# A change to a kernel

A Trainium2 kernel in raw Bass. Each change is traced through the code before it is run; then its result is given, and at the end why.

## The inputs

From the reference program:

~~~python
D_MODEL = 1024
BATCH = 1
SEQ = 512
DEPTH = 1
ATT_PATTERNS = ((128, 1), (512, 4), (2048, 16))
ATT_GROUPS = len(ATT_PATTERNS)
ATT_HEADS = 8
ATT_HEAD_DIM = 64
ATT_WIDTH = ATT_HEADS * ATT_HEAD_DIM
ATT_BLOCK = 128
RWKV_WIDTH = D_MODEL
RWKV_HEAD_DIM = 64
RWKV_HEADS = RWKV_WIDTH // RWKV_HEAD_DIM
DECAY_LORA = 64
AAA_LORA = 64
GATE_LORA = 160
D_FF = 2816
CONV_WIDTH = 3
N_BRANCHES = 2
ATT_IN = ATT_GROUPS * 3 * ATT_WIDTH
RWKV_IN = 3 * RWKV_WIDTH + DECAY_LORA + AAA_LORA + GATE_LORA
GATE_IN = N_BRANCHES * D_MODEL
N_IN = ATT_IN + RWKV_IN + GATE_IN
RMS_EPS = 1e-6
GN_EPS = 64e-5
CHUNK = 64
Q_BLOCK = 128
MLA_HEADS = 8
MLA_NOPE = 64
MLA_ROPE = 32
MLA_QK = MLA_NOPE + MLA_ROPE
MLA_V = 64
Q_LORA = 256
KV_LORA = 128
ROPE_BASE = 10000.0
CA_HEADS = 8
CA_HEAD_DIM = 64
LEFT_CHUNKS = 8
BAND = (LEFT_CHUNKS + 1) * CHUNK
MAX_REL = 256
MLA_WIDTH = MLA_HEADS * MLA_V
CA_WIDTH = CA_HEADS * CA_HEAD_DIM
N_GROUPS = 4
EXPERTS_PER_GROUP = 8
TOP_K = 2
EXPERT_FF = 256
def setup_inputs(seed=0):
    out = dict(first_inputs(seed))
    for name, value in second_inputs(seed + 1).items():
        if name != "x":
            out[name + "_2"] = value
    return out
def setup_inputs(seed=0):
    import zlib
    import numpy as np
    out = dict(_drawn_inputs(seed))
    spreads = {}
    factors = {'norm1_w': 2.967,
     'b_gate': 4.536,
     'w2': 7.34,
     'a0': 4.233,
     'k_k': 4.53,
     'k_a': 3.9,
     'lnx_w': 4.505,
     'lnx_b': 7.19,
     'conv_b': 3.769,
     'g_mix_2': 4.79,
     'g_q_2': 8.0,
     'g_kv_2': 8.0,
     'b_rg_2': 18.691,
     'b_re_2': 17.972,
     'g_final_2': 7.793,
     'g_ffn_2': 5.404}
    for name, (base, spread) in spreads.items():
        noise = np.random.default_rng([zlib.crc32(name.encode()), seed]).standard_normal(out[name].shape)
        drawn = base * np.exp(spread * noise) if base else spread * noise
        out[name] = __import__('jax').numpy.asarray(drawn.astype(out[name].dtype))
    for name, factor in factors.items():
        out[name] = (out[name] * factor).astype(out[name].dtype)
    return out
~~~

## The kernel

This version passes the check below. Parts that the changes do not touch are left out, as marked.

~~~python
from contextlib import ExitStack
import numpy as np
import concourse.bass as bass
from concourse import mybir
F32 = mybir.dt.float32
F32R = mybir.dt.float32r
I32 = mybir.dt.int32
ACT = mybir.ActivationFunctionType
ALU = mybir.AluOpType
AX = mybir.AxisListType
P = 128
T = 512
D = 1024
KT = D // P
R = 4
SLOT = 2048
# ... lines 17 to 23 left out
SLOTS = 64
# ... lines 25 to 94 left out
def job_made(quad, name, part):
    return quad * NJOBS + JOB_AT[name, part] + 1
def job_bank(name, part):
    return 4 + 2 * (JOB_AT[name, part] % 2)
def job_emptied(quad, i):
    engine = JOBS[i][2]
    return engine, quad * PER_QUAD[engine] + sum(who == engine for _, _, who in JOBS[:i + 1])
class Link:
    def __init__(self, eng, sem):
        self.eng, self.sem, self.n, self.off = eng, sem, 0, 0
# ... lines 105 to 110 left out
def build(nc, a, stop=99):
    with ExitStack() as ctx:
# ... lines 113 to 116 left out
        def sem(name):
            return ctx.enter_context(nc.semaphore(name))
# ... lines 119 to 124 left out
        arena = sb("arena", [P, 37888])
        ps = ctx.enter_context(nc.psum_tensor("ps", [P, 8, 512], F32))
        def area(at, *dims):
            n = int(np.prod(dims))
            v = arena[:, at:at + n]
            if len(dims) == 1:
                return v
            if len(dims) == 2:
                return v.rearrange("p (a b) -> p a b", b=dims[1])
            return v.rearrange("p (a b c) -> p a b c", b=dims[1], c=dims[2])
# ... lines 135 to 208 left out
        H3_PIECES = [(hT[:, k, :], H3_HIGH[:, k, :], H_LOW[:, k, :]) for k in range(KT)]
        OB_PIECES = [(OB[:, k, :], OB_HIGH[:, k, :], OB_LOW[:, k, :]) for k in range(4)]
        M2_PIECES = [(merged2[:, k, :], M2_HIGH[:, k, :], M2_LOW[:, k, :]) for k in range(KT)]
        PIECE_AT = {"OA": 0, "H3": 4, "OB": 12, "M2": 16}
        def out_weight(i):
            m = FIRST["mla_out"] + 4 + i
            size = SLOT // 2 if i < 4 or (i < 12 and i % 2 == 1) else SLOT
            high = OUT_W_HIGH[i % 2 + (2 if i >= 4 else 0)]
            return m, high[:, 0:size], ring[:, m % R, 0:size], W_LOW[:, m % R, 0:size]
        H4_HIGH, H4_LOW = [rounded("h4_" + n, offset_of["arena"] + at * 4, KT, T) for n, at in (("high", 6656), ("low", 10752))]
        IN2_W_HIGH = [rounded(f"in2_w_high_{i}", offset_of["arena"] + at * 4, SLOT)[:, :] for i, at in enumerate((14848, 28672))]
        def in2_weight(i):
            m = FIRST["in2"] + i
            size = SLOT // 2 if i == 2 else SLOT
            return m, IN2_W_HIGH[i % 2][:, 0:size], ring[:, m % R, 0:size], W_LOW[:, m % R, 0:size]
        H2T = area(4096, 4, D)
        H2_HIGH = rounded("h2_high", offset_of["hT"], 4, D)
        H2_LOW = rounded("h2_low", offset_of["arena"] + 4096 * 4, 4, D)
        PICKS = rounded("picks", offset_of["arena"] + 10240 * 4, 2, 4, 2 * SLOTS)
        XE = area(8192, 2, 8, 2 * SLOTS)
        SG, MH, MHT = area(11264, 256), area(11520, 256), area(11776, 2, 2 * SLOTS)
        YO = area(12288, 2, D)
        WR, BRT = area(12288, KT, 36), area(12576, 36)
        RL, LOGITS = area(12672, 4, 36), area(8192, T)
        rt_ = [area(12832 + 160 * i, 160) for i in range(12)]
        C2S = small[:, 88:96]
        mod2 = small[:, 96:144]
        rt_e = area(14880, 20)
        MCON = area(14912, 224)
# ... lines 238 to 244 stand in the diff
        EXPERT_W = [ring[:, (FIRST["moe"] + i) % R, :] for i in range(R)] + [area(28672 + i * SLOT, SLOT) for i in range(2)]
        SECOND_W = [area(at + i * SLOT, SLOT) for at, count in ((16384, 4), (32768, 2)) for i in range(count)]
        EPSC, GNC, ZERO, ONE, ZSINK = [small[:, i:i + 1] for i in range(5)]
        NM, DEN = [small[:, at:at + 4].rearrange("p (a b) -> p a b", b=2) for at in (6, 10)]
        RD = small[:, 14:16]
        PK = small[:, 144:160].rearrange("p (a b c) -> p a b c", b=2, c=4)
        OMU, OKA, GAIN = small[:, 20:47], small[:, 48:56], small[:, 56:64]
        PLS = [small[:, 64:72], small[:, 72:80]]
        ZERO8 = small[:, 80:88]
        RSTD = sb("rstd", [P, T])[:, :]
        full = [sem(f"full{i}") for i in range(R)]
        half_done = sem("half_done")
        freed = {"A": sem("freed_by_act"), "D": sem("freed_by_dve")}
        act_link, dve_link, pool_link = sem("act_link"), sem("dve_link"), sem("pool_link")
        got_const, got_x, got_lora, got_g2, got_masks, got_x1 = [sem(n) for n in (
            "got_const", "got_x", "got_lora", "got_g2", "got_masks", "got_x1")]
        squared, summed, rooted, normed = sem("squared"), sem("summed"), sem("rooted"), sem("normed")
        first_full = [sem(f"first_block_loaded_{i}") for i in range(8 - FIRST_ON_PE)]
        first_summed, first_columned, first_scaled = sem("first_summed"), sem("first_columns_made"), sem("first_scaled")
        consts_made, columned = sem("consts_made"), sem("columns_made")
        ada_full, ada_used = [sem("ada_even_loaded"), sem("ada_odd_loaded")], sem("ada_used")
        scaled = sem("scaled")
        logged = sem("logarithm_made")
        lora_ready = sem("lora_ready")
        made = sem("made")
        emptA, emptD = sem("emptied_by_act"), sem("emptied_by_dve")
        chan, cum, decay, maskp = sem("chan_ready"), sem("cum_ready"), sem("decay_ready"), sem("masked_by_pool")
        stepped, state_ready = sem("stepped"), sem("state_ready")
        y_made, mean_made, var_made, g_made = sem("y_made"), sem("mean_made"), sem("var_made"), sem("g_made")
        y_added, centred, y_sq, y_root, y_final = [sem(n) for n in (
            "y_added", "centred", "y_squared", "y_rooted", "y_final")]
        wo_high, wo_low, merged_high, merged_low = [sem(n) for n in (
            "w_o_high_made", "w_o_low_made", "merged_high_made", "merged_low_made")]
        out_w_high, out_w_low, piece_high, piece_low = [sem(n) for n in (
            "out_weights_high", "out_weights_low", "piece_high_made", "piece_low_made")]
        in2_w_high, in2_w_low, h4_high = [sem(n) for n in ("in2_weights_high", "in2_weights_low", "h4_high_made")]
        gate_ready, lat_gate = sem("gate_ready"), sem("latent_gate_ready")
        scored, masked, peaked, probbed, turned, turnedS, weighed, outed, diag_made = [sem(n) for n in (
            "scored", "masked", "peaked", "probbed", "turned", "turned_copied", "weighed", "outed", "diagonal_made")]
        squares_added = sem("squares_added")
        ADDED_AT = {1: 0, 2: KT - 1, 4: 2 * (KT - 1)}
        norm_scaled, norm_applied = sem("norm_scaled"), sem("norm_applied")
        SCALED_AT, APPLIED_AT = {1: 0, 3: 8, 4: 16}, {1: 0, 2: 8, 3: 16, 4: 24}
        h_high, w_high, w_low = [sem(n) for n in ("h_high_made", "weights_high_made", "weights_low_made")]
        h1_high, h1_low, w_split, w1_high = [sem(n) for n in ("h1_high_made", "h1_low_made", "weights_split", "weights_cast")]
        convd, silud, hidd = sem("conv_scaled"), sem("silu_ready"), sem("hidden_ready")
        silu_c, got_bias, got_pos, got_router = sem("silu_c"), sem("got_bias"), sem("got_positions"), sem("got_router")
        bias_row, bias_out = sem("bias_row"), sem("bias_out")
        lat_sq, lat_sum, lat_root, lat_ready = [sem("latent_" + n) for n in ("squared", "summed", "rooted", "ready")]
        angled, rotated, band_ready = sem("angled"), sem("sines"), sem("band_ready")
        h2_high, h2_low = sem("h2_high_made"), sem("h2_low_made")
        logits_copied, logits_turned = sem("logits_copied"), sem("logits_turned")
        routed, route_exp, h2_made, h2_ready, selected, ranked, counted, rounds_ready, indexed = [sem(n) for n in (
            "logits_made", "route_exp", "h2_made", "h2_ready", "selected", "ranked", "counted", "rounds_ready", "indexed")]
        gu_done, down_made, placed, gathered, xe_ready, silu_m, mhid = [sem(n) for n in (
            "gate_up_done", "down_made", "placed", "gathered", "tokens_ready", "moe_silu", "moe_hidden")]
        expert_full = [sem("expert_" + n) for n in ("gate_even", "gate_odd", "up_even", "up_odd", "down_even", "down_odd")]
        second_full = [sem("second_" + n) for n in ("gate_even", "gate_odd", "up_even", "up_odd", "down_even", "down_odd")]
        hid_turned, hid_ready = sem("moe_hidden_turned"), sem("moe_hidden_ready")
# ... lines 304 to 309 stand in the diff
        out_scaled = sem("out_scaled")
        stored = sem("stored")
        HALVES = {"lora": (0, 3), "rkv": (0, 24), "rw_out": (8, 8), "qk": (12, 12), "v": (6, 6),
                  "at_gate": (8, 0), "at_out": (0, 8), "w_o": (0, 8), "up": (0, 44), "down": (0, 8),
                  "in2": (9, 8), "lat2": (14, 14), "mla_out": (8, 8), "band_out": (8, 8),
                  "w_out2": (0, 8), "moe": (0, 8)}
        BEFORE, na, nd = {}, 0, 0
        for ph, _k in PHASES:
            BEFORE[ph] = {"A": na, "D": nd}
            x_, y_ = HALVES.get(ph, (0, 0))
            na, nd = na + x_, nd + y_
        def full_value(m):
            up0, up1 = FIRST["up"], FIRST["up"] + 22
            ups = sum(1 for x in range(up0, min(m, up1 - 1) + 1) if x % R == m % R)
            return 16 * (m // R + 1 + ups)
        def drain_psum(pe, phase):
            for e in "AD":
                if BEFORE[phase][e]:
                    pe.wait_ge(freed[e], BEFORE[phase][e])
        def bc(v, n):
            return v.unsqueeze(2).broadcast_to([v.shape[0], v.shape[1], n])
        def rep(v, n):
            return v.unsqueeze(1).broadcast_to([v.shape[0], n, v.shape[1]])
        def chunks(v):
            return v.rearrange("p (c k) -> p c k", k=C)
        def chunks2(v):
            return v.rearrange("p s (c k) -> p s c k", k=C)
        def rep2(v):
            return v.unsqueeze(1).unsqueeze(1).broadcast_to([P, 2, 4, C])
# ... lines 339 to 343 left out
        def parts1(pair, i):
            qt, hp = pair
# ... lines 346 to 361 left out
        def parts_mla(pair, i):
            qt, hp = pair
# ... lines 364 to 368 left out
        def parts_band(pair, i):
            qt, hp = pair
# ... lines 371 to 382 left out
        def _(sp):
            for src, dst in ((a["consts"][:, 0:CONST_AT["near"][0]], const[:]), (a["cols"], cols[:])):
                sp.dma_start(dst, src).then_inc(got_const, 16)
            xv = a["x"].rearrange("(k p) t -> p k t", p=P)
            n = [0]
            def load(src, parts=P):
                m = n[0]
                n[0] += 1
                if m >= R:
                    sp.wait_ge(half_done, 2 * (m - R) + 2)
                size = src.shape[1] * src.shape[2]
                dst = ring[0:parts, m % R, 0:size].rearrange("p (k c) -> p k c", c=src.shape[2])
                sp.dma_start(dst, src).then_inc(full[m % R], 16)
            def wcols(w, c0, nc_=256):
                return w.rearrange("(k p) c -> p k c", p=P)[:, :, c0:c0 + nc_]
            def load_summed(i):
                sp.dma_start(FIRST_W[i], wcols(a["w_ada"], (FIRST_ON_PE + i) * 256)).then_inc(first_full[i], 16)
# ... lines 400 to 402 left out
            sp.dma_start(x_in, xv).then_inc(got_x, 16)
            for i in range(FIRST_ON_PE, len(FIRST_W)):
                load_summed(i)
            sp.dma_start(W2A2[0:64, :], a["w2"]).then_inc(got_lora, 16)
            sp.dma_start(W2A2[64:128, :], a["a2"]).then_inc(got_lora, 16)
            def load_ada(step):
                for i in ADA_STEPS[step]:
                    if i >= 2:
                        sp.wait_ge(ada_used, i - 1)
                    name, j = ("w_ada", 8 + i // 2) if i < 32 else ("w_ada_2", (i - 32) // 2)
                    rows = a[name].rearrange("(k p) c -> p k c", p=P)[:, i % 2 * 4:i % 2 * 4 + 4]
                    sp.dma_start(ADA_TILE[i % 2], rows[:, :, j * 256:j * 256 + 256]).then_inc(ada_full[i % 2], 16)
# ... lines 415 to 426 left out
            sp.wait_ge(made, 4 * NJOBS)
            sp.wait_ge(emptD, 4 * PER_QUAD["D"])
            sp.wait_ge(emptA, 4 * PER_QUAD["A"])
            sp.dma_start(G2[:, 0, :], a["g2"][0:128, :]).then_inc(got_g2, 16)
            sp.dma_start(G2[0:32, 1, :], a["g2"][128:160, :]).then_inc(got_g2, 16)
# ... lines 432 to 439 left out
            for i, c0 in enumerate(AFTER):
                load_ada(20 + i)
                load(wcols(a["w_in"], c0))
                if i == 3:
                    sp.wait_ge(half_done, 2 * FIRST["qk"])
                    sp.dma_start(masks, a["consts"][:, CONST_AT["near"][0]:CONST_AT["near"][0] + 1792]).then_inc(got_masks, 16)
# ... lines 446 to 449 left out
            for g in range(4):
                load(wcols(a["w_o"], g * 256))
                if g == 0:
                    sp.wait_ge(scored, SCORED[len(pairs)])
                    sp.dma_start(xT, xv).then_inc(got_x1, 16)
            upv = a["w_up"].rearrange("(k p) (g c) -> p g k c", p=P, g=2)
            first = n[0]
            def up_load(m, j):
                for g in range(2):
                    dst = ring[:, m % R, :].rearrange("p (g k c) -> p g k c", g=2, c=P)[:, g]
                    sp.dma_start(dst, upv[:, g, :, j]).then_inc(full[m % R], 8 * 2)
            with sp.Fori(0, 5) as i:
                for j in range(R):
                    m = first + j
                    sp.wait_ge(half_done, i * (2 * R) + (2 * (m - R) + 2))
                    up_load(m, bass.ds(i * (R * P) + j * P, P))
            for j in range(20, 22):
                m = first + j
                sp.wait_ge(half_done, 2 * (m - R) + 2)
                up_load(m, bass.ds(j * P, P))
# ... lines 470 to 485 left out
            for c in range(2):
                load(wcols(a["w_uv_2"], c * 256))
            for g in range(4):
                load(wcols(a["w_in_2"], 1952 + g * 256))
            for g in range(4):
                load(wcols(a["w_oa_2"], g * 256))
            for g in range(4):
                load(wcols(a["w_in_2"], 1952 + D + g * 256))
                load(wcols(a["w_ob_2"], g * 256))
            for g in range(4):
                load(wcols(a["w_out_2"], g * 256))
            if stop < 6:
                return
            gv = a["w_gate_2"].rearrange("e (p k) f -> p e k f", p=P)
            uv = a["w_up_2"].rearrange("e (p k) f -> p e k f", p=P)
            wd = a["w_down_2"].rearrange("e (k p) d -> p e k d", p=P)
            PARTS = ((0, gv, 256), (1, uv, 256), (2, wd, D))
            def expert_load(dst, w, c_, expert, signal):
                sp.dma_start(dst.rearrange("p (k c) -> p k c", c=c_),
                             w[:, expert].rearrange("p e k c -> p (e k) c")).then_inc(signal, 16)
            for part, w, c_ in PARTS:
                for e in range(2):
                    sp.wait_ge(half_done, 2 * (n[0] - R) + 2 * min(2 * part + e, R - 1) + 2)
                    expert_load(EXPERT_W[2 * part + e], w, c_, bass.ds(e, 1), expert_full[2 * part + e])
            for part, w, c_ in PARTS:
                for e in range(2):
                    expert_load(SECOND_W[2 * part + e], w, c_, bass.ds(2 + e, 1), second_full[2 * part + e])
            for part, w, c_ in PARTS:
                sp.wait_ge(*((gu_done, 3), (gu_done, 4), (down_made, 2))[part])
# ... lines 515 to 533 stand in the diff
                sp.dma_start(outv[:, k:k + 2], hT[:, k:k + 2]).then_inc(stored, 16)
            sp.wait_ge(stored, 16 * 4)
        @block.tensor
        def _(pe):
            n = [0]
            def slot():
                m = n[0]
                n[0] += 1
                pe.wait_ge(full[m % R], full_value(m))
                return m
            def half(m, hf, bank, rhs, width=P, kts=KT, out=None, start=True, stop=True, inc=1, cols_=256, slot_=None):
                w = ring[:, m % R, 0:kts * cols_].rearrange("p (k c) -> p k c", c=cols_)
                dst = ps[0:width, bank, :] if out is None else out
                for k in range(kts):
                    mm = pe.matmul(dst, w[:, k, hf * P:hf * P + width], rhs(k),
                                   start=(start and k == 0), stop=(stop and k == kts - 1))
                mm.then_inc(half_done, inc)
            def wait_bank(phase, hh, who):
                cnt = who(hh)
                if cnt:
                    pe.wait_ge(freed[cnt[0]], cnt[1])
            pe.wait_ge(got_const, 32)
            def norm_sum(k_norm, first=0, last=KT):
                for k in range(first, last):
                    pe.wait_ge(squared, KT * k_norm + k + 1)
                    mm = pe.matmul(ps[:, 6, :], ones, hT[:, k, :], start=(k == 0), stop=(k == KT - 1))
                if last == KT:
                    mm.then_inc(summed, 1)
            def norm_total(k_norm):
# ... lines 563 to 1110 left out
            rounds = pe.value_load(NRD[0:1, 0:1].bitcast(I32), min_val=1, max_val=T // SLOTS)
# ... lines 1112 to 1123 left out
            def expert_pair(pair, j, weights, full_, loaded):
                pe.wait_ge(xe_ready, pair * 2 + 2)
                for part in range(2):
                    for k in range(KT):
                        for e in range(2):
                            if k == 0:
                                pe.wait_ge(full_[2 * part + e], loaded)
                            w = weights[2 * part + e].rearrange("p (k c) -> p k c", c=256)
                            mm = pe.matmul(ps[e * SLOTS:(e + 1) * SLOTS, 2 + part, 0:256],
                                           XE[:, j, k, e * SLOTS:(e + 1) * SLOTS], w[:, k, :],
                                           start=(k == 0), stop=(k == KT - 1))
                    mm.then_inc(gu_done, 1)
                gather(pair * 2 + 4, 1 - j, 0)
                gather(pair * 2 + 4, 1 - j, 1)
                pe.wait_ge(mhid, pair + 1)
                for f in range(2):
                    mm = pe.transpose(ps[:, 6, f * P:f * P + P], MH[:, f * P:f * P + P], ident)
                mm.then_inc(hid_turned, 1)
                pe.wait_ge(hid_ready, pair + 1)
                pe.wait_ge(copied["A"], pair + 1)
                pe.wait_ge(copied["D"], pair + 1)
                for e in range(2):
                    pe.wait_ge(full_[4 + e], loaded)
                for c in range(2):
                    for f in range(2):
                        for e in range(2):
                            w = weights[4 + e].rearrange("p (k c) -> p k c", c=D)
                            mm = pe.matmul(ps[e * SLOTS:(e + 1) * SLOTS, 4 + c, :], MHT[:, f, e * SLOTS:(e + 1) * SLOTS],
                                           w[:, f, c * 512:c * 512 + 512], start=(f == 0), stop=(f == 1))
                mm.then_inc(down_made, 1)
# ... lines 1154 to 1163 stand in the diff
                        mm.then_inc(mix_turned, 1)
            pe.wait_ge(freed["D"], BEFORE["moe"]["D"] + 1)
            norm_sum(5)
        @block.scalar
        def _(act):
            lg = Link(act, logged)
            act.wait_ge(got_const, 32)
            def norm_square(k, ready, value):
                act.wait_ge(ready, value)
                act.activation(hT[:, k, :], xT[:, k, :], ACT.Square).then_inc(squared, 1)
            def norm_apply(k_norm, gains, shifts):
                for k in range(KT):
                    act.wait_ge(norm_scaled, SCALED_AT[k_norm] + k + 1)
                    act.activation(hT[:, k, :], hT[:, k, :], ACT.Identity, scale=gains[:, k:k + 1],
                                   bias=shifts[:, k:k + 1]).then_inc(norm_applied, 1)
            def norm_root(k_norm):
                act.preload_act_table_set("natural_log_exp_and_others")
                act.wait_ge(summed, k_norm + 1)
                lg.done(act.activation(RSTD, ps[:, 6, :], ACT.Ln, scale=1.0 / D, bias=EPSC))
                act.activation(RSTD, RSTD, ACT.Exp, scale=-0.5, bias=ZERO).then_inc(rooted, 1)
            act.wait_ge(consts_made, 1)
            act.wait_ge(got_x, 16)
            for k in range(KT):
                act.activation(hT[:, k, :], x_in[:, k, :], ACT.Square).then_inc(squared, 1)
            norm_root(0)
            for k in range(KT):
                act.wait_ge(first_scaled, k + 1)
                act.activation(hT[:, k, :], hT[:, k, :], ACT.Identity, bias=mod[:, k:k + 1]).then_inc(normed, 1)
            if stop < 1:
                return
            act.wait_ge(got_lora, 32)
            for i, (dst, rows) in enumerate(((LOW, P), (GLO, P), (GLO2, 32))):
                act.wait_ge(half_done, 2 * FIRST["lora"] + (1, 2, 4)[i])
                act.activation(dst[0:rows], ps[0:rows, i, :], ACT.Identity,
                               scale=OMU[0:rows, 24 + i:25 + i], bias=ZERO[0:rows]).then_inc(scaled, 1)
# ... lines 1199 to 1204 left out
            act.activation(ZSINK, ZERO, ACT.Copy).then_inc(lora_ready, 1)
# ... lines 1206 to 1214 left out
            for q in range(4):
# ... lines 1216 to 1225 left out
                def scale_own(i):
# ... lines 1227 to 1229 left out
                    act.activation(tmp[hf][part], ps[:, (q * 6 + i) % 4, :], ACT.Identity,
                                   scale=OMU[:, o:o + 1], bias=ZERO).then_inc(scaled, 1)
# ... lines 1232 to 1241 left out
                for s in range(2):
                    act.wait_ge(emptD, job_emptied(q, JOB_AT["ssq", s])[1])
                    lg.done(act.activation(tmp[s][10], tmp[s][10], ACT.Ln, bias=ZERO))
                    act.activation(tmp[s][10], tmp[s][10], ACT.Exp, scale=-0.5, bias=ZERO).then_inc(decay, 1)
# ... lines 1246 to 1266 left out
            def y_roots(j):
# ... lines 1268 to 1272 left out
                act.activation(rs, rs, ACT.Exp, scale=-0.5, bias=ZERO).then_inc(y_root, 1)
# ... lines 1274 to 1331 left out
            def out_weight_high(i):
                if i >= 16:
                    return
                m, high, full_, _ = out_weight(i)
# ... lines 1336 to 1338 left out
                act.activation(high, full_, ACT.Copy).then_inc(out_w_high, 1)
# ... lines 1340 to 1432 left out
            def up_col(tap, g, jj, cb):
                base = (COL_AT["conv_w"] + tap * 44 if tap < 3 else COL_AT["conv_b"]) + g * FT
                i = cb(jj)
                return cols[:, base + i:base + i + 1] if isinstance(i, int) else cols[:, bass.ds(i + base, 1)]
# ... lines 1437 to 1462 left out
            def in2_weight_high(i):
                if i >= 9:
                    return
                m, high, full_, _ = in2_weight(i)
# ... lines 1467 to 1469 left out
                act.activation(high, full_, ACT.Copy).then_inc(in2_w_high, 1)
# ... lines 1471 to 1483 left out
            act.activation(ANG[:, 0:2, :], ANG[:, 0:2, :], ACT.Sin, bias=ZERO).then_inc(rotated, 1)
# ... lines 1485 to 1504 left out
            act.activation(LRT, LRT, ACT.Exp, scale=-0.5, bias=ZERO).then_inc(lat_root, 2)
# ... lines 1506 to 1516 left out
            for g in range(4):
                for i in range(2 * g, 2 * g + 2):
                    act.activation(LAT_GATE[i], LAT_GATE[i], ACT.Sigmoid, bias=ZERO).then_inc(lat_gate, 1)
# ... lines 1520 to 1525 left out
            for g in range(4):
                for hf in range(2):
# ... lines 1528 to 1533 left out
                    act.activation(gate2[:, i % 2, :], ps[:, i % 2, :], ACT.Sigmoid, bias=ZERO).then_inc(freed["A"], 1)
# ... lines 1535 to 1556 left out
            for hf in range(2):
                for tt in range(4):
                    act.activation(H2_HIGH[:, tt, hf * 512:hf * 512 + 512], H2T[:, tt, hf * 512:hf * 512 + 512],
                                   ACT.Copy).then_inc(h2_high, 1)
            act.activation(SINK[:, 0:1], ZERO, ACT.Copy).then_inc(copied["A"], 1)
            for b in range(2):
                act.activation(SINK[:, 2 + b:3 + b], ZERO, ACT.Copy).then_inc(y_stored[b], 16)
            act.wait_ge(rounds_ready, 1)
            rounds = act.value_load(NRD[0:1, 0:1].bitcast(I32), min_val=1, max_val=T // SLOTS)
            ybuf = a["y_scratch"].rearrange("(e t) d -> t e d", t=2 * SLOTS)
            def tokens(value, par, hf):
                act.wait_ge(gathered, value)
                act.activation(XE[:, par, 4 * hf:4 * hf + 4].rearrange("p k s -> p (k s)"), ps[:, hf, :],
                               ACT.Copy).then_inc(xe_ready, 1)
            tokens(1, 0, 0)
            tokens(2, 0, 1)
            with act.Fori(0, rounds) as r:
                with act.Fori(0, 8) as i:
                    for j in range(2):
                        pair = r * 16 + i * 2 + j
                        act.wait_ge(gu_done, pair * 2 + 3)
                        act.activation(SG, ps[:, 2, 0:256], ACT.Silu).then_inc(silu_m, 1)
                        tokens(pair * 2 + 3, 1 - j, 0)
                        tokens(pair * 2 + 4, 1 - j, 1)
                        act.wait_ge(down_made, pair + 2)
                        act.wait_ge(y_stored[j], r * 128 + i * 16 + 16)
                        act.activation(YO[:, j, 0:512], ps[:, 4, :], ACT.Copy).then_inc(copied["A"], 1)
                        act.wait_ge(copied["A"], pair + 2)
                        act.wait_ge(copied["D"], pair + 2)
# ... lines 1586 to 1592 stand in the diff
        @block.gpsimd
        def _(pool):
            if stop < 1:
                return
            for q in range(4):
                for li, b in enumerate(LEVELS):
                    for g in range(2):
                        if li == 0:
                            pool.wait_ge(made, job_made(q, "akT", g))
                            pool.wait_ge(emptD, job_emptied(q, JOB_AT["abT", g])[1])
                        elif li == 1:
                            pool.wait_ge(made, job_made(q, "rkT", g))
                        else:
                            pool.wait_ge(made, job_made(q, f"y{LEVELS[li - 2]}", g))
                        pool.tensor_tensor(chunks2(work(6 if li % 2 == 0 else 8, g)), chunks2(work(5, g)),
                                           rep2(cst(f"level{b}")), ALU.mult).then_inc(maskp, 1)
            def weights_low(j, value):
                pool.wait_ge(w_high, value)
                slot_ = (FIRST["up"] + j) % R
                pool.tensor_tensor(W_LOW[:, slot_, :], ring[:, slot_, :], W_HIGH[:, j % 2, :].bitcast(F32), ALU.subtract).then_inc(w_low, 1)
            for j in range(2):
                weights_low(j, j + 1)
            with pool.Fori(0, 5) as i:
                for j in range(2, 2 + R):
                    weights_low(j, i * R + (j + 1))
            for d in range(12):
                slot_, size = (FIRST["down"] + d) % R, (2048, 2048, 1536)[d % 3]
                pool.wait_ge(w_high, 22 + d + 1)
                pool.tensor_tensor(W_LOW[:, slot_, 0:size], ring[:, slot_, 0:size], W_HIGH[:, d % 2, 0:size].bitcast(F32),
# ... lines 1622 to 1634 left out
            pool.dma_start(BT, bass.AP(a["bias_scratch"].tensor, 127, [[639, P], [P * 640, 8], [1, T]])).then_inc(got_bias, 16)
# ... lines 1636 to 1644 left out
            rounds = pool.value_load(NRD[0:1, 0:1].bitcast(I32), min_val=1, max_val=T // SLOTS)
            with pool.Fori(0, rounds) as r:
# ... lines 1647 to 1649 left out
                pool.tensor_tensor(SINK[:, 10:11], ZERO, ZERO, ALU.add).then_inc(round_held, 1)
                for tt in range(4):
                    for w in range(2):
                        pool.indirect_dma_start(GY[:, 2 * tt + w, :], None, a["y_scratch"],
                                                bass.IndirectOffsetOnAxis(ap=IDX[:, 2 * tt + w:2 * tt + w + 1], axis=0)).then_inc(fetched[tt], 16)
                pool.wait_ge(round_held, r + 1)
        @block.vector
        def _(dve):
            lk = Link(dve, dve_link)
            tt, ts, stt = dve.tensor_tensor, dve.tensor_scalar, dve.scalar_tensor_tensor
            lk(dve.memset(EPSC, EPS))
            lk(dve.memset(GNC, GN_EPS))
            dve.memset(ZERO, 0.0).then_inc(dve_link, 1)
# ... lines 1663 to 1665 left out
            lk.done(ts(OMU, col("mu", 0, 27), -1.0, 1.0, ALU.mult, ALU.add))
            ts(OKA, col("k_a", 0, 8), -1.0, 1.0, ALU.mult, ALU.add).then_inc(consts_made, 1)
            def add_rows(j, w, c, first):
                if first and j >= 5:
                    dve.wait_ge(columned, j - 4)
                for k in range(len(c)):
                    if first and k == 0:
                        ins = ts(ACC[:, j % 5, :], w[:, 0, :], c[0], None, ALU.mult)
# ... lines 1674 to 1686 left out
            def gain(m, which, w):
                lk.done(ts(GAIN, m[:, which * 24 + 8:which * 24 + 16], 1.0, None, ALU.add))
# ... lines 1689 to 1693 left out
            for i, w in enumerate(FIRST_W):
                dve.wait_ge(first_full[i], 16)
                lk.done(ts(FIRST_SUM[:, i, :], w[:, 0, :], col("c", 0), None, ALU.mult))
# ... lines 1697 to 1734 left out
            for q in range(4):
# ... lines 1736 to 1745 left out
                for s in range(2):
# ... lines 1747 to 1749 left out
                    lk.done(ts(t_[9], t_[1], col("k_k", 2 * q + s), None, ALU.mult))
                    tt(t_[10], t_[9], t_[9], ALU.mult).then_inc(chan, 1)
                for s in range(2):
                    made_wait(q, "ssq", s)
                    ts(tmp[s][10], ps[:, job_bank("ssq", s), :], 1e-24, None, ALU.max).then_inc(emptD, 1)
                    add_previous(2 + s)
                for s in range(2):
# ... lines 1757 to 1760 left out
                    lk.done(ts(t_[10], t_[4], col("k_a", j), OKA[:, j:j + 1], ALU.mult, ALU.add))
# ... lines 1762 to 1869 left out
            def out_weight_low(i):
                if i >= 16:
                    return
                _, high, full_, low = out_weight(i)
                dve.wait_ge(out_w_high, i + 1)
                tt(low, full_, high.bitcast(F32), ALU.subtract).then_inc(out_w_low, 1)
# ... lines 1876 to 1880 left out
            def attend(u0, parts_of, prob, OT, split_beside=False):
                def peaks(i):
# ... lines 1883 to 1896 left out
                    ts(NM[:, i % 2, :], peak, -pt["scale"], None, ALU.mult).then_inc(peaked, 1)
# ... lines 1898 to 1972 left out
            def up_slot(jj, cb, lbase):
# ... lines 1974 to 1985 left out
                high, low = ((HID_HIGH[:, i, :], HID_LOW[0][:, i, :]) if isinstance(i, int) else
                             [v.rearrange("p a t -> p (a t)") for v in (HID_HIGH[:, bass.ds(i, 1), :], HID_LOW[1][:, bass.ds(i - 2, 1), :])])
# ... lines 1988 to 1992 left out
            def up_col(tap, g, jj, cb):
                base = COL_AT["conv_w"] + tap * 44 + g * FT
                i = cb(jj)
                return cols[:, base + i:base + i + 1] if isinstance(i, int) else cols[:, bass.ds(i + base, 1)]
# ... lines 1997 to 2010 left out
            def in2_weight_low(i):
                _, high, full_, low = in2_weight(i)
                dve.wait_ge(in2_w_high, i + 1)
                tt(low, full_, high.bitcast(F32), ALU.subtract).then_inc(in2_w_low, 1)
# ... lines 2015 to 2031 left out
            lk.done(ts(ANG[:, 2, :], ANG[:, 2, :], cst("freq"), None, ALU.mult))
            for i_, quarter in enumerate((0.0, 0.25)):
                o_, tr = ANG[:, i_, :], ANG[:, 3, :]
                lk.done(ts(tr, ANG[:, 2, :], 1.0 / (2 * np.pi), quarter, ALU.mult, ALU.add))
                lk.done(ts(tr, tr, ROUND, -ROUND, ALU.add, ALU.add))
# ... lines 2037 to 2039 left out
                lk.done(ts(o_, o_, quarter * 2 * np.pi, PI_, ALU.add, ALU.min))
                ins = ts(o_, o_, -PI_, None, ALU.max)
# ... lines 2042 to 2046 left out
            lk.done(ts(SIN, ANG[:, 0, :], cst("rotsign"), None, ALU.mult))
# ... lines 2048 to 2087 left out
            ts(ONE, ZERO, 1.0, None, ALU.add).then_inc(band_ready, 1)
# ... lines 2089 to 2138 left out
            for tt_ in range(4):
                lk.done(tt(WIDE[:, tt_], LE[:, tt_].rearrange("p (g e) -> p g e", e=8), bc(OG[:, tt_], 8), ALU.mult))
            for tt_ in range(4):
                red(ES[:, tt_], WIDE[:, tt_].rearrange("p g e -> p e g"), ALU.add)
# ... lines 2143 to 2152 left out
            W1, W2 = rt_[9][:, 0:4], rt_[9][:, 4:8]
            lk.done(ts(W1, ex[:, :, 4], 1.0, None, ALU.add))
            lk.done(tt(W1, W1, GS, ALU.mult))
            lk.done(dve.reciprocal(W1, W1))
            lk.done(tt(W2, W1, ex[:, :, 4], ALU.mult))
            for tt_ in range(4):
                lk.done(dve.tensor_copy(WGT[:, 2 * tt_:2 * tt_ + 1], W1[:, tt_:tt_ + 1]))
                lk.done(dve.tensor_copy(WGT[:, 2 * tt_ + 1:2 * tt_ + 2], W2[:, tt_:tt_ + 1]))
            for F_, O_ in ((F1, O1), (F2, O2)):
                for tt_ in range(4):
                    lk.done(tt(F_[:, tt_].rearrange("p (g e) -> p g e", e=8), bc(OG[:, tt_], 8), rep(O_[:, tt_], 4), ALU.mult))
            tt(SEL, F1, F2, ALU.add).then_inc(selected, 1)
            def low_tokens(hf):
                for tt_ in range(4):
                    dve.wait_ge(h2_high, 4 * hf + tt_ + 1)
                    tt(H2_LOW[:, tt_, hf * 512:hf * 512 + 512], H2T[:, tt_, hf * 512:hf * 512 + 512],
                       H2_HIGH[:, tt_, hf * 512:hf * 512 + 512].bitcast(F32), ALU.subtract).then_inc(h2_low, 1)
            low_tokens(0)
            dve.wait_ge(ranked, 1)
            dve.wait_ge(counted, 1)
            lk.done(dve.tensor_copy(RK, ps[:, 6, 0:128].rearrange("p (t e) -> p t e", e=32)))
            lk.done(dve.tensor_reduce(NRD[:, 1:2], ps[:, 3, 0:32], AX.X, ALU.max))
            lk.done(ts(NRD[:, 1:2], NRD[:, 1:2], 1.0 / SLOTS, (SLOTS - 1.0) / SLOTS - 0.5 + 0.5 / SLOTS, ALU.mult, ALU.add))
            lk.done(ts(NRD[:, 1:2], NRD[:, 1:2], ROUND, -ROUND, ALU.add, ALU.add))
            dve.tensor_copy(NRD[:, 0:1].bitcast(I32), NRD[:, 1:2]).then_inc(rounds_ready, 1)
            far = 4096.0
            lk.done(stt(RM[:, :, 0:32], SEL, -far, RK, ALU.mult, ALU.add))
            lk.done(ts(RM[:, :, 0:32], RM[:, :, 0:32], far, None, ALU.add))
            lk.done(ts(RM[:, :, 32:34], RM[:, :, 0:2], -float(SLOTS), None, ALU.add))
# ... lines 2182 to 2187 stand in the diff
                   rank_.broadcast_to([P, 4, SLOTS]), ALU.is_equal).then_inc(placed, 1)
            place(0, 0, 0)
            place(1, 0, 1)
            low_tokens(1)
            two = lambda ap: ap.rearrange("p (t w) -> p t w", w=2)
            for w, F_ in enumerate((F1, F2)):
                lk.done(tt(SEL, F_, RK, ALU.mult))
                red(two(RANK2)[:, :, w], SEL, ALU.add)
                lk.done(tt(F_, F_, rep(ROWS, 4), ALU.mult))
                red(two(ROW0)[:, :, w], F_, ALU.add)
            lk.done(dve.memset(GX, 0.0))
            dve.wait_ge(rounds_ready, 1)
            rounds = dve.value_load(NRD[0:1, 0:1].bitcast(I32), min_val=1, max_val=T // SLOTS)
            def mix_second(r, tt_):
                dve.wait_ge(half_mixed, r * 4 + (tt_ + 1))
# ... lines 2203 to 2216 stand in the diff
                        for second in range(2):
                            place(i * 4 + (2 * j + 2 + second), 1 - j, second)
                        dve.wait_ge(gu_done, pair * 2 + 4)
                        dve.wait_ge(silu_m, pair + 1)
                        tt(MH, ps[:, 3, 0:256], SG, ALU.mult).then_inc(mhid, 1)
                        dve.wait_ge(hid_turned, pair + 1)
                        dve.tensor_copy(MHT.rearrange("p f s -> p (f s)"), ps[:, 6, 0:256]).then_inc(hid_ready, 1)
                        dve.wait_ge(down_made, pair + 2)
                        dve.wait_ge(y_stored[j], r * 128 + i * 16 + 16)
                        dve.tensor_copy(YO[:, j, 512:D], ps[:, 5, :]).then_inc(copied["D"], 1)
                dve.wait_ge(placed, r * 32 + 34)
                ts(RM, RM, -float(SLOTS), None, ALU.add).then_inc(round_link, 1)
                dve.wait_ge(round_link, r * 5 + 5)
                for tt_ in range(4):
                    dve.wait_ge(fetched[tt_], r * 32 + 32)
                    stt(GX[:, tt_, :], GY[:, 2 * tt_, :], WGT_IN[:, 2 * tt_:2 * tt_ + 1], GX[:, tt_, :],
                        ALU.mult, ALU.add).then_inc(half_mixed, 1)
                    if tt_ >= 1:
                        mix_second(r, tt_ - 1)
                mix_second(r, 3)
            for k in range(KT):
                dve.wait_ge(mix_turned, k + 1)
                stt(xT[:, k, :], ps[:, MIX_BANK[k], :], mod2[:, 40 + k:41 + k], xT[:, k, :], ALU.mult, ALU.add).then_inc(freed["D"], 1)
            dve.wait_ge(rooted, 6)
            for k in range(KT):
                stt(hT[:, k, :], xT[:, k, :], col("g_final_2", k), RSTD, ALU.mult, ALU.mult).then_inc(out_scaled, 1)
def kernel(**inputs):
    import numpy as _np
    import concourse.bacc as _bacc
# ... lines 2246 to 2289 left out
~~~

## The check

Each version is built for the chip and then run in the instruction-level simulator with its race detector on. The run must end, and the outputs must be finite and agree with the reference within bounds. A version can fail by a data race, a semaphore race, a deadlock, NaN or inf, wrong values, a read of memory that it has not written, or a refusal by the build. The simulator fills memory that was never written with NaN and refuses most reads of bytes that still belong to an earlier tile.

## Change 1, to the kernel above

~~~diff
--- before.py
+++ after.py
@@ -238,7 +238,7 @@
         BEF, SLOT_NO, ROWS = MCON[:, 0:128], MCON[:, 128:192], MCON[:, 192:224]
         SEL, F1, F2 = [area(15136 + 128 * i_, 4, 32) for i_ in range(3)]
         RK, RM = area(15520, 4, 32), area(15648, 4, 34)
-        NRD, SINK = area(15844, 4), area(15848, 12)
+        NRD, SINK = area(15844, 4), area(15848, 16)
         IDX = area(15796, 8).bitcast(mybir.dt.uint32)
         WGT, ROW0, RANK2, RANK_IN, WGT_IN = [area(15804 + 8 * i_, 8) for i_ in range(5)]
         GY, GX = area(16384, 8, D), area(24576, 4, D)
@@ -304,6 +304,7 @@
         copied = {"A": sem("result_by_act"), "D": sem("result_by_dve")}
         y_stored = [sem("results_stored_even"), sem("results_stored_odd")]
         fetched = [sem(f"fetched{i}") for i in range(4)]
+        step_begun = sem("step_begun")
         mixed = [sem(f"mixed_{i}") for i in range(4)]
         MIX_BANK = (6, 0, 1, 2, 3, 4, 5, 7)
         mix_turned, round_link, half_mixed, round_held = [sem(n) for n in ("mix_turned", "round_link", "half_mixed", "round_held")]
@@ -515,19 +516,21 @@
                 for e in range(2):
                     expert_load(EXPERT_W[2 * part + e], w, c_, bass.ds(4 + e, 1), expert_full[2 * part + e])
             for part, w, c_ in PARTS:
-                sp.wait_ge(*((gu_done, 7), (gu_done, 8), (down_made, 4))[part])
+                sp.wait_ge(*((gu_done, 5), (gu_done, 6), (down_made, 3))[part])
                 for e in range(2):
-                    expert_load(EXPERT_W[2 * part + e], w, c_, bass.ds(6 + e, 1), expert_full[2 * part + e])
+                    expert_load(SECOND_W[2 * part + e], w, c_, bass.ds(6 + e, 1), second_full[2 * part + e])
             sp.wait_ge(rounds_ready, 1)
             rounds = sp.value_load(NRD[0:1, 0:1].bitcast(I32), min_val=1, max_val=T // SLOTS)
             with sp.Fori(2, rounds * 8) as q:
                 quad = sp.snap(q % 8, min_val=0, max_val=7)
-                for j in range(2):
+                for j, buffers, full_ in ((0, EXPERT_W, expert_full), (1, SECOND_W, second_full)):
                     pair = q * 2 + j
+                    if j:
+                        sp.wait_ge(step_begun, q + 1)
                     for part, w, c_ in PARTS:
-                        sp.wait_ge(*((gu_done, pair * 2 + 1), (gu_done, pair * 2 + 2), (down_made, pair + 1))[part])
+                        sp.wait_ge(*((gu_done, pair * 2 - 1), (gu_done, pair * 2), (down_made, pair))[part])
                         for e in range(2):
-                            expert_load(EXPERT_W[2 * part + e], w, c_, bass.ds(quad * 4 + (2 * j + e), 1), expert_full[2 * part + e])
+                            expert_load(buffers[2 * part + e], w, c_, bass.ds(quad * 4 + (2 * j + e), 1), full_[2 * part + e])
             outv = a["out"].rearrange("(k p) t -> p k t", p=P)
             for k in range(0, KT, 2):
                 sp.wait_ge(out_scaled, k + 2)
@@ -1154,10 +1157,10 @@
             expert_pair(0, 0, EXPERT_W, expert_full, 16)
             expert_pair(1, 1, SECOND_W, second_full, 16)
             with pe.Fori(1, rounds * 8) as q:
-                for j in range(2):
-                    expert_pair(q * 2 + j, j, EXPERT_W, expert_full, q * 32 + j * 16)
+                expert_pair(q * 2, 0, EXPERT_W, expert_full, q * 16 + 16)
+                expert_pair(q * 2 + 1, 1, SECOND_W, second_full, q * 16 + 16)
             for tt in range(4):
-                pe.wait_ge(mixed[tt], rounds)
+                pe.wait_ge(mixed[tt], rounds + 1)
                 for k in range(KT):
                     mm = pe.transpose(ps[:, MIX_BANK[k], tt * P:tt * P + P], GX[:, tt, k * P:k * P + P], ident)
                     if tt == 3:
@@ -1586,7 +1589,7 @@
                         act.dma_start(ybuf[:, bass.ds(i * 2 + j, 1), :].rearrange("t e d -> t (e d)"),
                                       YO[:, j, :]).then_inc(y_stored[j], 16)
                 for tt in range(4):
-                    act.wait_ge(mixed[tt], r + 1)
+                    act.wait_ge(mixed[tt], r + 2)
             for k in range(KT):
                 norm_square(k, freed["D"], BEFORE["moe"]["D"] + k + 1)
             norm_root(5)
@@ -2182,6 +2185,8 @@
             ts(SINK[:, 4:5], ZERO, 1.0, None, ALU.add).then_inc(copied["D"], 1)
             ts(SINK[:, 6:7], ZERO, 1.0, None, ALU.add).then_inc(down_made, 1)
             ts(SINK[:, 8:9], ZERO, 1.0, None, ALU.add).then_inc(gu_done, 2)
+            for tt_ in range(4):
+                ts(SINK[:, 12 + tt_:13 + tt_], ZERO, 1.0, None, ALU.add).then_inc(mixed[tt_], 1)
             def place(col_, par, second):
                 rank_ = RM[:, :, col_:col_ + 1] if isinstance(col_, int) else RM[:, :, bass.ds(col_, 1)]
                 tt(PICKS[:, par, :, second * SLOTS:(second + 1) * SLOTS], SLOT_NO.unsqueeze(1).broadcast_to([P, 4, SLOTS]),
@@ -2203,14 +2208,19 @@
                 stt(GX[:, tt_, :], GY[:, 2 * tt_ + 1, :], WGT_IN[:, 2 * tt_ + 1:2 * tt_ + 2], GX[:, tt_, :],
                     ALU.mult, ALU.add).then_inc(mixed[tt_], 1)
             with dve.Fori(0, rounds) as r:
+                dve.wait_ge(mixed[0], r + 1)
                 ts(RANK_IN, RANK2, 0.0, SLOTS - 1.0, ALU.max, ALU.min).then_inc(round_link, 1)
                 dve.wait_ge(round_link, r * 5 + 1)
                 tt(IDX, RANK_IN, ROW0, ALU.add).then_inc(indexed, 1)
+                dve.wait_ge(mixed[1], r + 1)
                 tt(WGT_IN, RANK_IN, RANK2, ALU.is_equal).then_inc(round_link, 1)
                 dve.wait_ge(round_link, r * 5 + 2)
+                dve.wait_ge(mixed[2], r + 1)
                 tt(WGT_IN, WGT_IN, WGT, ALU.mult).then_inc(round_link, 1)
+                dve.wait_ge(mixed[3], r + 1)
                 ts(RANK2, RANK2, -float(SLOTS), None, ALU.add).then_inc(round_link, 1)
                 with dve.Fori(0, 8) as i:
+                    ts(SINK[:, 9:10], ZERO, 1.0, None, ALU.add).then_inc(step_begun, 1)
                     for j in range(2):
                         pair = r * 16 + i * 2 + j
                         dve.wait_ge(down_made, pair + 1)
~~~

### Trace

1. The hunks in order.
 - `SINK` grows from 12 to 16 floats at arena 15848.
 - One semaphore is added, `step_begun`.
 - SP: pair 3 goes to `SECOND_W`/`second_full`. The loop puts even pairs in `EXPERT_W` and odd pairs in `SECOND_W`, with new thresholds and a wait on `step_begun`.
 - PE: the expert loop uses both buffer sets with `q * 16 + 16`. The final `mixed` wait becomes `rounds + 1`.
 - ACT: the `mixed` wait becomes `r + 2`.
 - DVE: four primes of `mixed`, four `mixed` waits at the start of a round, and one `step_begun` increment per step.

2. Space. `SINK` now covers 15848..15863. `NRD` ends at 15848 and `GY` begins at 16384. `RM` (15648..15783), `IDX` (15796..15803) and the five 8-wide areas (15804..15843) lie below. Among the printed areas of this phase, nothing owns 15860..15863. Columns 12 to 15 are written by `ts(SINK[:, 12 + tt_:13 + tt_], ZERO, ...)` and nothing printed reads them. Column 9 lies between the printed users of 8 and 10. These are SBUF fp32 operands on the Vector engine, the same form as `SINK[:, 8:9]`. The printed semaphores come to roughly 160, and one more stays under the 256 on the core, of which some are reserved.

3. Do the `SECOND_W` addresses collide with something live? The list gives 16384 + i*2048 for four tiles, so 16384..24575, and 32768..36863 for the down weights. `GY = area(16384, 8, D)` is exactly 16384..24575. The gate and up buffers of odd pairs therefore share every byte with `GY`. `GX` (24576..28671) and the last two `EXPERT_W` tiles (28672..32767) are clear. The old code filled `SECOND_W` once only; now it is refilled in every round, so both directions of this overlap need an order.

4. Thresholds. `gu_done` is primed with 2 and PE adds 2 per pair, so gate of pair p is done at 2p+3 and up at 2p+4. `down_made` is primed with 1, so pair p is done at p+2. The previous user of a buffer is now pair p-2: gate 2p-1, up 2p, down p. The loop waits `pair * 2 - 1`, `pair * 2`, `pair`, which match. For pair 3 before the loop, pair 1 gives 5, 6 and 3, which match the new constants. Pair 2 still waits 3, 4 and 2, the values for pair 0. TensorE matmuls complete in program order per the Trainium skill on the tensor engine, so a count on the last matmul of a part covers that part's reads.

5. Load counts. `expert_full` reaches 16 with pair 0, 32 with pair 2, and 16(q+1) with pair 2q. PE waits `q * 16 + 16`: q=1 gives 32, q=2 gives 48, q=7 gives 128. `second_full` goes the same way with pairs 1, 3, 5. Could two loads on one semaphore mix their partial increments? A later load into a buffer starts only after PE has consumed the earlier one, and PE waited for its full count, so only one is in flight per semaphore. The expert number `quad * 4 + (2 * j + e)` gives 8..11 at q=2, and 0..3 at q=8 through `q % 8`.

6. Does a refill of `SECOND_W` overwrite `GY` while the mix still reads it? Take q=8, j=1, pair 17: its `gu_done` wait of 33 is met by pair 15, before the gather ends. The closing wait is `sp.wait_ge(step_begun, q + 1)`, here 9. DVE makes eight increments in round 0, and the ninth stands inside the inner loop of r=1. Before that DVE waits for each `mixed[tt]` at r+1 = 2. The prime gives 1 and `mix_second(0, tt_)` gives the second. `mix_second` first waits `half_mixed`, so both `GY` rows of each tt have been read. Those reads followed `fetched[tt_] >= 32`, so the gather's writes have landed too. The first `GY` refill of round 1 therefore follows every read and write of round 0's `GY`. For q=16 the values are 17 and `mixed >= 3`, and the same holds.

7. The other direction: does the gather write `GY` over weights still being read? Pool's waits before the gather are left out. The gather reads `y_scratch`, which pair 15 writes through `y_stored[1]` as the last odd pair. ACT issues that store after `down_made` at pair+2 and both `copied` counts. Any wait that lets the gather read pair 15's rows also follows all of PE's reads of `SECOND_W` in that round. The next odd load is held by step 6, so none is in flight beside the gather.

8. Can the `step_begun` wait close a cycle? SP at q has already issued `EXPERT_W` for pair 2q when it waits. DVE reaches step q after step q-1, whose pairs were loaded in earlier SP trips. At q=8 DVE also needs round 0's mix, which needs the gather and the stores of pairs 0 to 15; all of those were loaded by q=7. During pair 15, PE gathers tokens for pair 16 from `placed`, which DVE has made from columns 32 and 33. No arrow leads from step q's start to pair 2q+1's weights, so SP is released. For q=2 the value is 3, the third step; steps 0 and 1 increment unwatched.

9. The `mixed` values. After round r each is r+2. ACT's wait `r + 2` and PE's `rounds + 1` agree. DVE's r+1 at r=0 is met by the prime alone, and at r=1 by round 0's mix. All printed increments of `mixed` and `step_begun` come from DVE, whose queue is strict FIFO in the Trainium skill's PSUM page, so the n-th increment has one source and nothing printed clears them.

10. Is the repeated write of `SINK[:, 9:10]` ordered? Between two of them DVE issues the `MH` product with `mhid`, PE waits on it and answers `hid_turned`, and DVE waits on that. The later write thus follows a round trip from a later DVE instruction. `ZERO` is a constant read, and its neighbours `ts(RANK2, ...)` and `place` do not touch column 9.

11. Last trips. SP ends at q = rounds*8-1, with both pairs loaded and used by PE's loop of the same end. With rounds=1 the loop runs q=2..7 and `step_begun` is awaited at 3..8, all of which DVE makes. No wait exceeds what is produced.

12. Weighing. No fault was found. The riskiest new access is the odd-pair load into bytes shared with `GY` at a round boundary. It is closed by `sp.wait_ge(step_begun, q + 1)` together with DVE's four `mixed` waits. The residual doubt lies in the unprinted Pool waits. The forecast is that the version passes.

Verdict before the run: it passes the check (chance of passing: 87 in 100).

### Result

The version passed the check. It also gave the right result on a Trainium2 chip.

## Why change 1 passed

A near version failed with a data race:

~~~text
RaceCondition: Single-core race (core 0)
WRITE(arena) without proper synchronization with prior op WRITE(arena) which is Activation instruction #852, but this WRITE is only synchronized with Activation instructions through #845.
Prior Instruction I-14744 : ACT Activation out=[dt.float32@arena_set+15851:[[37888, 128], [1, 1]]] in=[dt.float32@small_set+2:[[160, 128], [1, 1]], 0, 1, 0] func=ActivationFunctionType.Copy  update:S[results_stored_odd]+=16
[cut]
~~~

From that version to this one:

~~~diff
--- before.py
+++ after.py
@@ -239,5 +239,5 @@
         SEL, F1, F2 = [area(15136 + 128 * i_, 4, 32) for i_ in range(3)]
         RK, RM = area(15520, 4, 32), area(15648, 4, 34)
-        NRD, SINK = area(15844, 4), area(15848, 12)
+        NRD, SINK = area(15844, 4), area(15848, 16)
         IDX = area(15796, 8).bitcast(mybir.dt.uint32)
         WGT, ROW0, RANK2, RANK_IN, WGT_IN = [area(15804 + 8 * i_, 8) for i_ in range(5)]
@@ -2187,5 +2187,5 @@
             ts(SINK[:, 8:9], ZERO, 1.0, None, ALU.add).then_inc(gu_done, 2)
             for tt_ in range(4):
-                ts(SINK[:, (1, 3, 5, 7)[tt_]:(2, 4, 6, 8)[tt_]], ZERO, 1.0, None, ALU.add).then_inc(mixed[tt_], 1)
+                ts(SINK[:, 12 + tt_:13 + tt_], ZERO, 1.0, None, ALU.add).then_inc(mixed[tt_], 1)
             def place(col_, par, second):
                 rank_ = RM[:, :, col_:col_ + 1] if isinstance(col_, int) else RM[:, :, bass.ds(col_, 1)]
~~~

The easiest place to break it was the dummy write that carries each prime of `mixed`. Such a write still needs bytes that no other engine writes unordered. In the sink, `act.activation(SINK[:, 0:1], ...)` and `SINK[:, 2 + b:3 + b]` take columns 0, 2 and 3, DVE's primes take 4, 6 and 8, and Pool takes 10. The new primes use 12 to 15, which exist because of `area(15848, 16)`, and column 9 was free for `step_begun`.

The near version put the primes on columns 1, 3, 5 and 7. Its message names `arena_set+15851`, which is 15848 + 3: ACT's write that raises `results_stored_odd` by 16. The message does not print the second write, but the diff moves no write except the primes, so it is DVE's prime of `mixed[1]`, the one on column 3. The counts agree: by then DVE's last printed `h2_high` wait is for 4. ACT's write comes after four more H2 copies, then the `copied` write and the even sink write, seven instructions on, and 845 + 7 = 852. The rule, from the message: two engines' writes to the same bytes need a synchronizing wait even when nobody reads the value.

The larger overlap, `SECOND_W` on `GY`, is held by `sp.wait_ge(step_begun, q + 1)` behind DVE's four `mixed` waits. A version without them is not run.

The trace in hindsight. The forecast was right. Step 2 settled the danger that the near version met, with column 9 between the users of 8 and 10 and 15860..15863 owned by nothing printed. It was thin, since beyond that it said that nothing reads columns 12 to 15 and never listed ACT's writes of 0, 2 and 3. Step 6 decided the `GY` overlap: pair 17 has gate wait 33, which pair 15 meets at 2*15+3, so only `step_begun` at 9, behind `mixed` at 2, holds the load. Steps 4, 5, 8, 9 and 11 recount correctly. Step 7 rested on Pool waits that are left out. The simulator run raised no race there, and the chip gave the right result, without proving the order.

To carry over. When a change primes a semaphore with a dummy write, list every engine's writes to that scratch area column by column, because an unread column that two engines write with no wait between them is still a race. When it also reuses a buffer that aliases another, trace the wait that orders each direction.
